# A change to a kernel

A Trainium2 kernel in Tile. Each change is traced through the code before it is run; then its result is given, and at the end why.

## The inputs

From the reference program:

~~~python
D_MODEL = 1024
BATCH = 1
SEQ = 512
DEPTH = 2
HEAD_DIM = 64
CONV_CH = 256
CONV_WIDTH = 3
HGRN_HEADS = 4
HGRN_DK = 64
HGRN_DV = 64
HGRN_QK = HGRN_HEADS * HGRN_DK
HGRN_WIDTH = HGRN_HEADS * HGRN_DV
CHUNK = 64
FOX_HEADS = 8
FOX_WIDTH = FOX_HEADS * HEAD_DIM
Q_BLOCK = 128
MIX_WIDTH = CONV_CH + HGRN_WIDTH + FOX_WIDTH
MIX_IN_SIZES = (CONV_CH, CONV_CH, CONV_CH,
                HGRN_QK, HGRN_QK, HGRN_WIDTH, HGRN_WIDTH,
                FOX_WIDTH, FOX_WIDTH, FOX_WIDTH, FOX_HEADS)
MIX_IN = sum(MIX_IN_SIZES)
D_FF = 2816
EPS = 1e-6
MASK_VALUE = -1e30
kernel_name = "hybrid_parallel_conv_hgrn2_fox_macaron"
_drawn_inputs = setup_inputs
def setup_inputs(seed: int = 0) -> dict:
    key = jax.random.key(seed)
    ks = jax.random.split(key, 17)
    nrm = jax.random.normal
    f32 = jnp.float32
    return {
        "x": nrm(ks[0], (BATCH, SEQ, D_MODEL), f32),
        "ffn1_norm": 1.0 + 0.02 * nrm(ks[1], (DEPTH, D_MODEL), f32),
        "ffn1_w_in": nrm(ks[2], (DEPTH, D_MODEL, 2 * D_FF), f32) * D_MODEL ** -0.5,
        "ffn1_w_out": nrm(ks[3], (DEPTH, D_FF, D_MODEL), f32) * D_FF ** -0.5,
        "mix_norm": 1.0 + 0.02 * nrm(ks[4], (DEPTH, D_MODEL), f32),
        "w_mix_in": nrm(ks[5], (DEPTH, D_MODEL, MIX_IN), f32) * D_MODEL ** -0.5,
        "conv_w": nrm(ks[6], (DEPTH, CONV_WIDTH, CONV_CH), f32) * CONV_WIDTH ** -0.5,
        "hgrn_lb_logits": nrm(ks[7], (DEPTH, HGRN_QK), f32),
        "hgrn_out_gain": 1.0 + 0.02 * nrm(ks[8], (DEPTH, HGRN_DV), f32),
        "fox_q_gain": 1.0 + 0.02 * nrm(ks[9], (DEPTH, HEAD_DIM), f32),
        "fox_k_gain": 1.0 + 0.02 * nrm(ks[10], (DEPTH, HEAD_DIM), f32),
        "fox_f_bias": 2.0 + 0.5 * nrm(ks[11], (DEPTH, FOX_HEADS), f32),
        "w_mix_out": nrm(ks[12], (DEPTH, MIX_WIDTH, D_MODEL), f32) * MIX_WIDTH ** -0.5,
        "ffn2_norm": 1.0 + 0.02 * nrm(ks[13], (DEPTH, D_MODEL), f32),
        "ffn2_w_in": nrm(ks[14], (DEPTH, D_MODEL, 2 * D_FF), f32) * D_MODEL ** -0.5,
        "ffn2_w_out": nrm(ks[15], (DEPTH, D_FF, D_MODEL), f32) * D_FF ** -0.5,
    }
def setup_inputs(seed=0):
    import zlib
    import numpy as np
    out = dict(_drawn_inputs(seed))
    spreads = {}
    factors = {'ffn1_norm': 3.086,
     'hgrn_out_gain': 6.995,
     'fox_q_gain': 8.0,
     'fox_k_gain': 8.0,
     'ffn2_norm': 5.439}
    for name, (base, spread) in spreads.items():
        noise = np.random.default_rng([zlib.crc32(name.encode()), seed]).standard_normal(out[name].shape)
        drawn = base * np.exp(spread * noise) if base else spread * noise
        out[name] = __import__('jax').numpy.asarray(drawn.astype(out[name].dtype))
    for name, factor in factors.items():
        out[name] = (out[name] * factor).astype(out[name].dtype)
    return out
~~~

## The kernel

This version passes the check below. Parts that the changes do not touch are left out, as marked.

~~~python
from contextlib import ExitStack
import concourse.bass as bass
import concourse.tile as tile
from concourse import mybir
from concourse._compat import with_exitstack
from concourse.masks import make_identity
F32 = mybir.dt.float32
F32R = mybir.dt.float32r
BF16 = mybir.dt.bfloat16
U8 = mybir.dt.uint8
I32 = mybir.dt.int32
AF = mybir.ActivationFunctionType
ALU = mybir.AluOpType
AX = mybir.AxisListType
LNEXP = "natural_log_exp_and_others"
SILU = "silu_and_others"
NOSYNC = mybir.DependencyInfo(mybir.DependencyClass.NoSync, mybir.DependencyReason.DATA)
BANKS = {"mm": 3, "sc": 2, "pt": 2, "po": 1}
LOOK, LAG = 3, 1
P = 128
T = 512
D = 1024
DEPTH = 2
KD = D // P
FF = 2816
NFF = FF // P
CHUNKS = ((0, 8), (8, 8), (16, 6))
ORDER_IN = ("P1", "P2", "P6", "P5", "P7", "P3", "P4")
ORDER_OUT = ("P2", "P1", "P5", "P6", "P7", "P3", "P4")
LEAD = 3
AHEAD_LOAD, AHEAD_SUM = 4, 4
FIRST = 6
SKEW_HELD, SKEW_MOVING = 16, 48
EPS = 1e-6
CH = 64
NCH = T // CH
HD = 64
NH = 8
C_X, C_B, C_C, H_Q, H_F, H_I, H_G = (256 * i for i in range(7))
F_Q, F_K, F_V, F_F = 1792, 2304, 2816, 3328
NEGATIVE = ("P1", "P7", "P4")
SUM = {
    "P2": (1, 0), "P1": (0, 0), "P5": (0, 0), "P6": (0, 0), "P7": (0, 1), "P3": (1, 1), "P4": (0, 0),
}
def plan(covered):
# ... lines 46 to 54 left out
    at = {s: n for n, s in enumerate(seq)}
    N = len(seq)
    todo, lives, loose = {n: [] for n in range(-1, N)}, [], []
    def when(n, rank, *what):
        todo[max(n, -1)].append((rank, what))
    def between(a, b, *what):
        loose.append((max(a, 0), max(b, 0), what))
# ... lines 62 to 128 left out
class Trunk:
    def __init__(self, ctx, tc):
# ... lines 131 to 133 left out
        self.const = ctx.enter_context(tc.tile_pool(name="const", bufs=1))
        self.res = ctx.enter_context(tc.tile_pool(name="res", bufs=1))
        self.wp = ctx.enter_context(tc.tile_pool(name="wp", bufs=1))
        self.ps = ctx.enter_context(
            tc.tile_pool(name="ps", bufs=1, space=bass.MemoryType.PSUM)
        )
        self.ident = self.const.tile([P, P], F32, tag="ident", name="ident")
        make_identity(nc, self.ident)
        self.ones_mean = self.const.tile([P, P], F32, tag="ones_mean", name="ones_mean")
        nc.vector.memset(self.ones_mean, 1.0 / D)
        self.epsc = self.const.tile([P, 1], F32, tag="epsc", name="epsc")
        nc.vector.memset(self.epsc, EPS)
        self.xT = self.res.tile([P, KD, T], F32, tag="xT", name="xT")
# ... lines 147 to 151 left out
    def build_consts(self, scratch):
        nc = self.nc
        c = self.const
        self.ones_r = c.tile([1, 1], F32, tag="ones_r", name="ones_r")
        nc.vector.memset(self.ones_r, 1.0)
        self.ones_blk = c.tile([P, P], F32, tag="ones_blk", name="ones_blk")
# ... lines 158 to 160 left out
        self.heads2 = c.tile([P, 2], F32, tag="heads2", name="heads2")
        nc.vector.memset(self.heads2, 0.0)
        for h in range(2):
            nc.vector.memset(self.heads2[64 * h : 64 * h + 64, h : h + 1], 1.0)
        self.smask = c.tile([P, T], F32, tag="smask", name="smask")
        nc.vector.memset(self.smask, 1.0)
        nc.vector.memset(self.smask.rearrange("p (c t) -> p c t", t=CH)[:, :, 0:1], 0.0)
        self.identb = c.tile([P, P], BF16, tag="identb", name="identb")
        nc.vector.tensor_copy(self.identb, self.ident)
        self.utri = c.tile([P, T], F32R, tag="utri", name="utri")
        self.maskb = c.tile([P, P], BF16, tag="maskb", name="maskb")
        self.lmask = c.tile([P, 6, P], U8, tag="lmask", name="lmask")
        ft = scratch(I32)[:, :P]
        pt = scratch(I32)[:, :P]
        nc.gpsimd.iota(ft, pattern=[[1, P]], base=0, channel_multiplier=0)
        nc.gpsimd.iota(pt, pattern=[[0, P]], base=0, channel_multiplier=1)
        ftf = scratch(F32)[:, :P]
        ptf = scratch(F32)[:, :P]
        nc.vector.tensor_copy(ftf, ft)
        nc.vector.tensor_copy(ptf, pt)
        x = scratch(I32)[:, :P]
        nc.vector.tensor_tensor(x, ft, pt, op=ALU.bitwise_xor)
        xf = scratch(F32)[:, :P]
        nc.vector.tensor_copy(xf, x)
        later = scratch(F32)[:, :P]
        nc.vector.tensor_tensor(later, ftf, ptf, op=ALU.is_gt)
        a = scratch(F32)[:, :P]
        b = scratch(F32)[:, :P]
        for l in range(1, 7):
# ... lines 190 to 192 left out
            nc.vector.tensor_mul(self.lmask[:, l - 1, :], a, later)
        nc.vector.tensor_scalar(self.maskb, later, scalar1=-1e30, scalar2=None, op0=ALU.mult)
        nc.vector.tensor_tensor(self.utri[:, :P], ftf, ptf, op=ALU.is_ge)
        of = scratch(F32)[:, P:]
        nc.vector.memset(of, 1.0)
        nc.vector.tensor_copy(self.utri[:, P:], of)
    def n(self, s):
        self.uid += 1
        return f"{s}_{self.uid}"
    def bank(self, tag):
        return self.ps.tile([P, T], F32, tag=tag, name=self.n(tag), bufs=BANKS[tag])
    def next4(self):
        self.ntog += 1
        return [self.bank(t) for t in (("mm", "mm", "mm", "po"), ("sc", "sc", "pt", "pt"))[self.ntog % 2]]
    def table(self, name):
        p = self.nc.scalar.preload_act_table_set(name)
        for user in self.tab_users:
            self.tc.add_manual_dep(p.ins, user, NOSYNC, reason="table order")
        self.tab_users = []
        self.tab = p.ins.name
    def act(self, out, in_, func, **kw):
        i = self.nc.scalar.activation(out, in_, func, **kw)
        if self.tab is not None:
            self.tc.add_manual_dep(i.ins, self.tab, NOSYNC, reason="table order")
        self.tab_users.append(i.ins.name)
        return i
    def follow(self, engine, i):
        if engine in self.chain:
            self.tc.add_manual_dep(i.ins, self.chain[engine], NOSYNC, reason="given order")
        self.chain[engine] = i.ins.name
    def granule(self, parts, kk, ahead=True, skew=0, keep=False):
        nc = self.nc
        c = sum(ap.shape[1] for ap in parts)
        st = self.wp.tile([P, 1024], F32, tag="st", name=self.n("st"), bufs=2)
        s3 = st[:, : kk * c].rearrange("p (k c) -> p k c", k=kk)
        at = 0
# ... lines 229 to 236 left out
    def parted(self, src, pieces=1, skew=0, keep=False):
        nc = self.nc
        n = src.shape[1]
        hl = self.wp.tile([P, 2 * 1024 + 64], F32R, tag="hl", name=self.n("hl"), bufs=3)
        hh, ll = (hl[:, a + skew : a + skew + n] for a in (0, 1024))
# ... lines 242 to 249 left out
        return hh, ll
    def mm3(self, acc, ah, al, bh, bl, first, last, parted=False, keep=False):
        nc = self.nc
        n = bh.shape[-1]
# ... lines 254 to 264 left out
    def stream(self, *args, **kw):
        for _ in self.stream_steps(*args, **kw):
            pass
# ... lines 268 to 300 left out
    def xact(self, k):
        return self.xh[k], self.xl[k]
    def begin_norm(self, gain_ap):
        nc = self.nc
        self.gain = self.const.tile([P, KD], F32, tag="gain", name=self.n("gain"), bufs=2)
        nc.sync.dma_start(self.gain, gain_ap.rearrange("(k p) -> p k", p=P))
        self.sqacc = None
    def norm_part(self, j, pool, xj=None, part=None):
# ... lines 309 to 311 left out
        if part != 1:
            x2 = self.res.tile([P, 2, T], F32R, tag=f"x{j}", name=self.n("x2"))
# ... lines 314 to 323 left out
        if j == 0:
            self.sqacc = self.res.tile([P, T], F32, tag="sqa", name=self.n("sqa"))
            nc.scalar.activation(self.sqacc, xj, AF.Square)
        else:
            sq = pool.tile([P, T], F32, tag=self.tt, name=self.n("sq"), bufs=self.tb)
            nc.scalar.activation(sq, xj, AF.Square)
            nc.vector.tensor_add(self.sqacc, self.sqacc, sq)
    def rsqrt(self, out, v, r, t, keep=False):
        nc = self.nc
        A, V = ((lambda i, e=e: self.follow(e, i)) if keep else (lambda i: i) for e in "av")
        A(self.act(t, r, AF.Square))
        V(nc.vector.scalar_tensor_tensor(out=t, in0=v, scalar=EPS, in1=t, op0=ALU.add, op1=ALU.mult))
        V(nc.vector.tensor_scalar(t, t, scalar1=-0.5, scalar2=1.5, op0=ALU.mult, op1=ALU.add))
        V(nc.vector.tensor_mul(out, r, t))
    def end_norm(self, bank, pool, keep=False):
        nc = self.nc
        nc.tensor.matmul(bank, self.ones_mean, self.sqacc, start=True, stop=True)
        r = pool.tile([P, T], F32, tag=self.tt, name=self.n("nr"), bufs=self.tb)
        t = pool.tile([P, T], F32, tag=self.tt, name=self.n("nt"), bufs=self.tb)
        self.table(LNEXP)
        A = (lambda i: self.follow("a", i)) if keep else (lambda i: i)
        A(self.act(r, bank, AF.Ln, bias=self.epsc))
        A(self.act(r, r, AF.Exp, scale=-0.5))
        self.inv = self.res.tile([P, T], F32, tag="inv", name=self.n("inv"))
        self.rsqrt(self.inv, bank, r, t, keep)
    def ffn(self, w_in, w_out, next_gain, covered, begin=None, out=None):
        nc = self.nc
        tc = self.tc
        with tc.tile_pool(name=self.n("ffn"), bufs=1) as fp:
# ... lines 353 to 376 left out
                def parts(k, kk, dg=dg):
                    r = slice((f0 + k) * P, (f0 + k + kk) * P)
                    return [w_out[r, dg * 512 : (dg + 1) * 512]]
# ... lines 380 to 405 left out
    def cover(self, fp, w_in, covered, begin, then):
# ... lines 407 to 409 left out
        for f in range(0, covered, 2):
            banks = self.next4()
            def parts(k, kk, f=f):
                r = slice(k * P, (k + kk) * P)
                return [w_in[r, f * P : (f + 2) * P], w_in[r, FF + f * P : FF + (f + 2) * P]]
            opening = f == 0
            def norm():
                self.end_norm(self.bank("pt" if self.ntog % 2 == 0 else "po"), fp)
                self.xparts = self.halves_of_x(fp)
                for _ in range(2 if begin is not None else 7):
                    next(self.xparts)
# ... lines 421 to 426 left out
            if opening and begin is not None:
                nt = iter(["xh4", "xl4", "xh5", "xl5", "xh6", "xl6", "r2", "r3", "r4", "r5"])
                self.build_consts(lambda dt: fp.tile([P, T], dt, tag=next(nt), name=self.n("c")))
                self.lower_bounds(logits, fp.tile([P, T], F32, tag="g1", name=self.n("lb"), bufs=2))
# ... lines 431 to 438 left out
            def finish(i, f=f, banks=banks):
                self.finish(fp, f, i, banks[2 * i], banks[2 * i + 1], f + 2 == covered)
# ... lines 441 to 444 left out
    def finish(self, fp, f, i, pg, pu, keep):
        self.values(fp, f, i, *self.clear(fp, pg, pu, keep), keep)
    def clear(self, fp, pg, pu, keep):
        nc = self.nc
        gi = fp.tile([P, T], F32, tag="g2", name=self.n("gi"), bufs=2)
        ui = fp.tile([P, T], F32, tag="u2", name=self.n("ui"), bufs=2)
        A, V = ((lambda i, e=e: self.follow(e, i)) if keep else (lambda i: i) for e in "av")
        V(nc.vector.tensor_mul(gi, pg, self.inv))
        V(nc.vector.tensor_mul(ui, pu, self.inv))
        A(self.act(gi, gi, AF.Silu))
        return gi, ui
    def values(self, fp, f, i, gi, ui, keep):
        V = (lambda i: self.follow("v", i)) if keep else (lambda i: i)
        a, k = divmod(f + i, 4)
        for b in range(2):
            V(self.hidden(self.quarter(fp, 0, a, b)[:, k, :], *(t[:, 256 * b : 256 * b + 256] for t in (gi, ui)), a != b))
    def enter(self, fp, w_in, then):
        nc = self.nc
        H = T // 2
        A, V = (lambda i, e=e: self.follow(e, i) for e in "av")
        def stream(f, banks, given):
            def parts(k, kk):
                r = slice(k * P, (k + kk) * P)
                return [w_in[r, f * P : (f + 2) * P], w_in[r, FF + f * P : FF + (f + 2) * P]]
            return self.stream_steps(
                [(bk, slice(c, c + P), None) for bk, c in zip(banks, (0, 256, 128, 384))],
                parts, self.xact, KD, given=given,
            )
        ba = self.next4()
        first = stream(0, ba, lambda k: k == KD - 2)
        for _ in range(4):
# ... lines 476 to 479 left out
        self.ngain = self.const.tile([P, KD], F32, tag="ngain", name=self.n("ngain"))
        A(nc.scalar.activation(self.ngain, self.gain, AF.Copy, scale=-1.0))
# ... lines 482 to 487 left out
        def quarter(a, b):
            X[a, b] = t = fp.tile([P, 4, H], F32, tag=f"r{2 + 2 * a + b}", name=self.n("xn"))
            for k in range(4):
                i = 4 * a + k
                V(nc.vector.scalar_tensor_tensor(
                    out=t[:, k, :], in0=self.xT[:, i, b * H : (b + 1) * H],
                    scalar=(self.gain if a == b else self.ngain)[:, i : i + 1],
                    in1=self.inv[:, b * H : (b + 1) * H], op0=ALU.mult, op1=ALU.mult,
                ))
        def high(name):
            c = ORDER_IN.index(name)
            src, other = X[SUM[name]], name in NEGATIVE
            hi, lo = (
                fp.tile([P, 4, H], F32R, tag=f"x{w}{c}", name=self.n("xc")) for w in "hl"
# ... lines 502 to 504 left out
            def low():
                V(nc.vector.scalar_tensor_tensor(
                    out=lo, in0=src, scalar=-1.0, in1=hi, op0=ALU.mult, op1=ALU.subtract
                ) if other else nc.vector.tensor_sub(lo, src, hi))
            lows[name] = low
        def add(x, y):
            V(nc.vector.tensor_add(X[x], X[x], X[y]))
        def both(name):
            high(name)
            lows[name]()
        def row():
            next(second)
            next(second, None)
        cleared = {}
        def clear(f, i):
            banks = bb if f else ba
            cleared[f, i] = self.clear(fp, banks[2 * i], banks[2 * i + 1], True)
        def values(f, i):
            self.values(fp, f, i, *cleared.pop((f, i)), True)
# ... lines 524 to 561 left out
    def quarter(self, fp, c, a, b):
        if (c, a, b) not in self.hq:
            self.hq[c, a, b] = fp.tile(
                [P, 4, T // 2], F32, tag=f"r{('0123', '4512')[c][2 * a + b]}", name=self.n("hq")
            )
        return self.hq[c, a, b]
    def hidden(self, out, g, u, other):
        if other:
            return self.nc.vector.scalar_tensor_tensor(
                out=out, in0=g, scalar=-1.0, in1=u, op0=ALU.mult, op1=ALU.mult
            )
        return self.nc.vector.tensor_mul(out, g, u)
    def halves_of_x(self, fp):
        nc = self.nc
        H = T // 2
        self.ngain = self.const.tile([P, KD], F32, tag="ngain", name=self.n("ngain"))
        nc.scalar.activation(self.ngain, self.gain, AF.Copy, scale=-1.0)
        X = {}
        for a, b in ((0, 0), (1, 0), (1, 1), (0, 1)):
            X[a, b] = t = fp.tile([P, 4, H], F32, tag=f"r{2 + 2 * a + b}", name=self.n("xn"))
# ... lines 582 to 591 left out
        def part(name):
            c = ORDER_IN.index(name)
            src = q(*SUM[name])
            hi, lo = (
                fp.tile([P, 4, H], F32R, tag=f"x{w}{c}", name=self.n("xc")) for w in "hl"
            )
            self.two(hi, lo, src, name in NEGATIVE)
            self.xc[name] = hi, lo
# ... lines 600 to 609 left out
        yield part("P4")
    def two(self, hi, lo, src, other):
        nc = self.nc
        if other:
            return (
                nc.scalar.activation(hi, src, AF.Copy, scale=-1.0),
                nc.vector.scalar_tensor_tensor(
                    out=lo, in0=src, scalar=-1.0, in1=hi, op0=ALU.mult, op1=ALU.subtract
                ),
            )
        return nc.scalar.copy(hi, src), nc.vector.tensor_sub(lo, src, hi)
    def halved(self, fp, w_in, w_out, covered):
        nc = self.nc
        H = T // 2
        seq, steps = plan(covered)
        A, V, G, S = (lambda i, e=e: self.follow(e, i) for e in "avgs")
        raw, sums, parts, mov = {}, {}, {}, {}
        def src(u, q):
            kind, w = u
            if kind == "I":
                r, c, v = (q % 2) * 512, (q // 2) * FF + w * P, w_in
            else:
                r, c, v = (CHUNKS[w[0]][0] + 4 * (q % 2)) * P, (q // 2) * 512 + w[1] * 256, w_out
            return v[r : r + 512, c : c + 2 * P].rearrange("(k p) c -> p k c", p=P)
        def load(u, q, tag):
            raw[u, q] = t = self.res.tile([P, 4, 2 * P], F32, tag=f"x{tag}", name=self.n("w"))
            S(nc.sync.dma_start(t, src(u, q)))
        def add(u, q, q2):
            G(nc.gpsimd.dma_start(raw[u, q], src(u, q2), accum_op=ALU.add))
        def total(u, name):
            q = lambda i: raw[u, i]
            if name == "S2" and u[0] == "I":
                sums[u] = fp.tile([P, 4, 2 * P], F32, tag="S", name=self.n("S"), bufs=2)
            t, a, b, op = {
                "S1": lambda: (q(2), q(2), q(3), ALU.add),
                "S2": lambda: (sums.get(u, q(2)), q(2), q(0), ALU.add),
                "S3": lambda: (q(0), sums[u], q(3), ALU.subtract),
                "S4": lambda: (q(1), q(1), sums[u], ALU.add),
            }[name]()
            V(nc.vector.tensor_tensor(t, a, b, op=op))
        def prepare(kind, w, p):
# ... lines 651 to 657 left out
            hl = self.wp.tile([P, 2 * 1024 + 64], F32R, tag="hl", name=self.n("hl"), bufs=3)
# ... lines 659 to 662 left out
        def moving(c, p):
            hi, lo = (
                fp.tile([P, 4, H], F32R, tag=f"m{w}", name=self.n("m"), bufs=2) for w in "hl"
            )
            a, v = self.two(hi, lo, self.quarter(fp, c, *SUM[p]), p in NEGATIVE)
            A(a), V(v)
            mov[c, p] = hi, lo
        def total_hidden(c, x, y):
            x, y = (self.quarter(fp, c, *q) for q in (x, y))
            V(nc.vector.tensor_add(x, x, y))
        def add_second(u):
            G(nc.gpsimd.dma_start(raw[u, 1], sums[u], accum_op=ALU.add))
# ... lines 675 to 678 left out
        def product(u, p, bank, start, stop, parted):
            hi, lo = parts.pop((u, p))
            xh, xl = self.xc[p] if u[0] == "I" else mov[u[1][0], p]
            for i in range(2):
                acc, c = bank[:, i * H : (i + 1) * H], slice(i * P, (i + 1) * P)
                for k in range(4):
                    self.mm3(
                        acc, hi[:, k, c], lo[:, k, c], xh[:, k, :], xl[:, k, :],
                        start and i == 0 and k == 0, stop and i == 1 and k == 3,
                        parted and i == 0 and k == 0, True,
                    )
        tmp = lambda tag: fp.tile([P, T], F32, tag=tag, name=self.n(tag), bufs=2)
        pair = lambda t: t.rearrange("p (i t) -> p i t", i=2)
        tags = {0: (0, 3), 1: (5, 1), 2: (4, 2)}
        self.hh, self.hl = [], []
        names = (("mm", "mm", "mm", "po"), ("sc", "sc", "pt", "pt"))
        def run(n):
            for name, args in steps[n]:
                do[name](*args)
        u = seq[0][:2]
        for q in (2, 0, 3, 1):
            raw[u, q] = t = fp.tile(
# ... lines 701 to 718 left out
        def bank(kind):
            used[kind] += 1
            return self.bank(names[ring[kind]][(used[kind] - 1) % 4])
        for n, (kind, w, p) in enumerate(seq):
# ... lines 723 to 764 left out
            else:
# ... lines 766 to 773 left out
                else:
                    q = (w - CHUNKS[c][0]) // 2
                    y = fp.tile([P, 2, T], F32, tag="S", name=self.n("y"), bufs=2)
                    V(nc.vector.tensor_mul(y[:, :, H:], pair(g2), pair(u2)))
                    V(nc.vector.tensor_mul(y[:, :, :H], pair(g1), pair(acc)))
                    hh, hl = (
                        fp.tile([P, 2, T], F32R, tag=f"r{t}", name=self.n("hh")) for t in tags[q]
# ... lines 781 to 792 left out
    def lower_bounds(self, logits, scratch):
        nc = self.nc
        used = 0
        def take(*shape):
            nonlocal used
            n = shape[0] * (shape[1] if len(shape) > 1 else 1)
            t = scratch[:, used : used + n]
            used += n
            return t.rearrange("p (l r) -> p l r", r=2) if len(shape) > 1 else t
# ... lines 802 to 818 left out
        self.lb = self.const.tile([P, DEPTH, 2], F32, tag="lb", name="lb")
        self.lb1 = self.const.tile([P, DEPTH, 2], F32, tag="lb1", name="lb1")
# ... lines 821 to 834 left out
        one = take(DEPTH, 2)
# ... lines 836 to 843 left out
    def mix(self, l, w, w_out, conv_w, out_gain, q_gain, k_gain, f_bias, next_gain):
        nc, tc = self.nc, self.tc
        FM2 = [slice(0, P), slice(P, 2 * P)]
        TOK = [slice(c, c + P) for c in (0, 128, 256, 384)]
        with tc.tile_pool(name=self.n("mix"), bufs=1) as mp:
            col = lambda name, n: mp.tile([P, n], F32, tag=name, name=self.n(name))
            pair = lambda p, tag, dt=F32: [
                p.tile([P, T], dt, tag=f"{tag}{i}", name=self.n(tag)) for i in range(2)
# ... lines 852 to 867 left out
            def cols(*spans):
                return lambda k, kk: [w[k * P : (k + kk) * P, a : a + n] for a, n in spans]
            def features_steps(spans, banks, mid=None):
                bs = [self.bank(t) for t in banks]
                yield from self.stream_steps(
                    [(b, c, None) for b, c in zip(bs, FM2)], cols(*spans), self.xact, KD, mid
                )
                return bs
            def features(*args):
                g = features_steps(*args)
                while True:
                    try:
                        next(g)
                    except StopIteration as e:
                        return e.value
            def tokens(a, banks=("mm", "mm")):
                bs = [self.bank(t) for t in banks]
                jobs = []
                for i in range(4):
                    acc = bs[i // 2][:, 256 * (i % 2) : 256 * (i % 2) + 256]
                    jobs.append((acc, slice(0, 256), TOK[i]) + ((False,) if i % 2 else ()))
                yield from self.stream_steps(jobs, cols((a, 256)), self.xact, KD)
                return bs
            with tc.tile_pool(name=self.n("hg"), bufs=1) as hp:
# ... lines 892 to 905 left out
                for i in range(4):
                    nc.tensor.matmul(
                        ib[:, i : i + 1], inv[0:1, TOK[i]], self.ones_r[0:1, 0:1],
                        start=True, stop=True,
                    )
                self.invc, self.inv2 = col("invc", 4), col("inv2", 4)
# ... lines 912 to 917 left out
                q2 = [mp.tile([P, 2, T], F32, tag=f"hy{i}", name=self.n("q2")) for i in range(2)]
                for i in range(2):
                    nc.vector.tensor_mul(q[i], bq[i], inv)
                    for hh in range(2):
                        r = slice(64 * hh, 64 * hh + 64)
                        nc.gpsimd.memset(q2[i][r, 1 - hh, :], 0.0)
                        nc.sync.dma_start(q2[i][r, hh, :], q[i][r, :])
                bv = [self.bank(t) for t in ("mm", "sc", "sc", "mm")]
                self.stream(
                    [(bv[i][:, :264], slice(0, 264), TOK[i]) for i in range(4)],
                    cols((H_I, 256), (F_F, 8)), self.xact, KD,
                )
                v = hp.tile([P, 4, 256], F32, tag="v", name=self.n("v"))
                zf = mp.tile([P, 4, NH], F32, tag="zf", name=self.n("zf"))
                for i in range(4):
                    nc.scalar.activation(
                        v[:, i, :], bv[i][:, :256], AF.Copy, scale=self.invc[:, i : i + 1]
                    )
                    nc.vector.scalar_tensor_tensor(
# ... lines 937 to 939 left out
                run = [self.hgrn(l, pr, hp, z[pr], q[pr], q2[pr], v, sg[pr], og) for pr in range(2)]
                half = [{}, {}]
                def projections():
                    for hf in range(2):
                        yield from self.fox_qkv(mp, hf, tokens, half)
                dense = projections()
                step = 0
                while run:
                    for g in list(run):
                        if next(g, "end") == "end":
                            run.remove(g)
                        step += 1
                        if step > 2:
# ... lines 953 to 956 left out
            with tc.tile_pool(name=self.n("at"), bufs=1) as ap_:
# ... lines 958 to 960 left out
                inv2 = ap_.tile([P, T], F32, tag="t", name=self.n("iv2"), bufs=self.tb)
                nc.scalar.activation(inv2, inv, AF.Square)
                def conv():
                    for i in range(2):
                        bx, bc = yield from features_steps(
                            [(C_X + i * P, P), (C_C + i * P, P)], ("mm", "mm")
                        )
                        self.conv_in(ap_, i, bx, bc, inv2, cw)
                    bb = yield from features_steps([(C_B, 256)], ("mm", "mm"))
                    for i in range(2):
                        self.conv_out(ap_, i, bb[i])
                def beside(attend, dense):
                    for n, _ in enumerate(attend):
                        if n >= 2:
                            next(dense, None)
                    for _ in dense:
                        pass
                self.begin_norm(next_gain)
                order = [2, 3, 4, 5, 0, 1, 6, 7]
                def rows(k0, a, n):
                    return lambda k, kk: [
                        w_out[order[k0 + k] * P : (order[k0 + k] + kk) * P, a : a + n]
                    ]
                def act(k0):
                    return lambda k: (self.yh[order[k0 + k]], self.yl[order[k0 + k]])
                def add(j, bank):
                    nc.vector.tensor_add(self.xT[:, j, :], bank, self.xT[:, j, :])
                def most():
                    for dg in range(4):
                        banks = [self.bank("mm") for _ in range(2)]
                        yield from self.stream_steps(
                            [(bk, c, None) for bk, c in zip(banks, FM2)],
                            rows(0, 256 * dg, 256), act(0), 6,
                        )
                        for i in range(2):
                            add(2 * dg + i, banks[i])
# ... lines 997 to 1009 left out
    def conv_in(self, pool, i, px, pc, inv2, cw):
        nc = self.nc
        u = pool.tile([P, T], F32, tag="t", name=self.n("cu"), bufs=self.tb)
        y = self.mp.tile([P, T], F32, tag=f"cyl{i}", name=self.n("cy"))
# ... lines 1014 to 1017 left out
        nc.scalar.activation(y, u, AF.Copy, scale=tap(2))
# ... lines 1019 to 1026 left out
    def conv_out(self, pool, i, pb):
        nc = self.nc
        y = self.cy[i]
        u = pool.tile([P, T], F32, tag="t", name=self.n("cu"), bufs=self.tb)
        nc.vector.tensor_mul(u, pb, self.inv)
        nc.vector.tensor_mul(u, y, u)
        self.yl[i] = self.mp.tile([P, T], F32R, tag=f"cyl{i}", name=self.n("cyl"))
        nc.scalar.copy(self.yh[i], u)
        nc.vector.tensor_sub(self.yl[i], u, self.yh[i])
    def hgrn(self, l, pr, hp, z, q, q2, v, sg, og):
        nc = self.nc
        tmp = lambda: hp.tile([P, T], F32, tag="t", name=self.n("t"), bufs=self.tb)
        own = lambda tag, shape: hp.tile(shape, F32, tag=f"{tag}{pr}", name=self.n(tag))
        lb, lb1 = self.lb[:, l, pr : pr + 1], self.lb1[:, l, pr : pr + 1]
        h, t, n = tmp(), tmp(), tmp()
        nc.vector.tensor_scalar(h, z, scalar1=0.0, scalar2=0.5, op0=ALU.min, op1=ALU.mult)
        nc.vector.tensor_sub(t, h, z)
        self.act(h, h, AF.Exp)
        self.act(n, t, AF.Exp)
        lk, b = own("lk", [P, 2, T]), own("b", [P, T])
        lf, k = lk[:, 0, :], lk[:, 1, :]
        nc.vector.scalar_tensor_tensor(out=lf, in0=n, scalar=lb, in1=h, op0=ALU.mult, op1=ALU.add)
        nc.vector.tensor_add(n, n, h)
# ... lines 1050 to 1076 left out
        qe = hp.tile([P, T], F32, tag=f"z{pr}", name=self.n("qe"))
# ... lines 1078 to 1080 left out
        U, dec, S = tmp(), tmp(), own("S", [P, HD, NCH])
        U3, dec3 = (a.rearrange("p (v c) -> p v c", c=NCH) for a in (U, dec))
        ub = [self.bank("pt") for _ in range(2)]
        for i in range(4):
            for par, hh in ((0, 0), (1, 1), (0, 1), (1, 0)):
                r = slice(CH * par, CH * par + CH)
                o = slice(64 * hh, 64 * hh + 64)
                nc.tensor.matmul(
                    ub[par][o, i * HD : (i + 1) * HD],
                    kt[r, i * P + 64 * hh : i * P + 64 * hh + 64],
                    v[r, i, pr * P + 64 * hh : pr * P + 64 * hh + 64], start=True, stop=True,
                )
        for par in range(2):
            nc.scalar.copy(
                U3[:, :, par::2], ub[par][:, :256].rearrange("p (i v) -> p v i", i=4)
            )
        nc.scalar.copy(dec3, dc.unsqueeze(1).to_broadcast([P, HD, NCH]))
        nc.vector.tensor_tensor_scan(
            S.rearrange("p v c -> p (v c)"), dec, U, 0.0, op0=ALU.mult, op1=ALU.add
        )
        yield
        A = own("A", [P, 2, 4, P])
        A8 = A.rearrange("p h i t -> p (h i) t")
        for lev in range(7):
            w = 2**lev // 2
            half = lambda a, i: a.rearrange("p (n two w) -> p n two w", two=2, w=w)[:, :, i, :]
            e = tmp()
            if lev < 2:
                if lev == 0:
                    nc.vector.tensor_mul(e, q, k)
                else:
                    self.act(half(e, 1), half(lf, 1), AF.Exp)
                    nc.vector.tensor_mul(half(e, 1), half(e, 1), half(q, 1))
                    nc.vector.tensor_mul(half(e, 0), half(e, 1), half(k, 0))
                sb = self.bank("sc")
                for i in range(4):
                    nc.tensor.matmul(
                        sb[:, i:8:4], e[:, i * P : (i + 1) * P], self.heads2, start=True, stop=True
                    )
                d = sb[:, :8].unsqueeze(2)
                if lev == 0:
                    nc.vector.tensor_mul(
                        A8, self.ident.unsqueeze(1).to_broadcast([P, 8, P]), d.to_broadcast([P, 8, P])
                    )
                else:
                    m = self.lmask[:, 0, 1::2].unsqueeze(1).to_broadcast([P, 8, P // 2])
                    nc.vector.copy_predicated(A8[:, :, 1::2], m, d.to_broadcast([P, 8, P // 2]))
                    S2 = own("lk", [P, NCH - 1, P])
                    for hh in range(2):
                        o = slice(64 * hh, 64 * hh + 64)
                        nc.gpsimd.memset(S2[o, :, 64 - 64 * hh : P - 64 * hh], 0.0)
                        nc.scalar.copy(
                            S2[o, :, o], S[o, :, : NCH - 1].rearrange("p v c -> p c v")
                        )
                yield
                continue
            n2 = T // (2 * w)
            ref = b.rearrange("p (n s) -> p n s", s=2 * w)[:, :, w - 1 : w].to_broadcast(
                [P, n2, w]
            )
            nc.vector.tensor_add(half(e, 0), half(kb, 0), ref)
            nc.vector.tensor_sub(half(e, 1), half(b, 1), ref)
            self.act(e, e, AF.Exp)
            e2 = tmp().rearrange("p (h t) -> p h t", h=2)
            nc.vector.tensor_mul(
                e2.rearrange("p h (n w) -> p h n w", w=w),
                half(e, 1).unsqueeze(1).to_broadcast([P, 2, n2, w]),
                q2.rearrange("p h (n two w) -> p h n two w", two=2, w=w)[:, :, :, 1, :],
            )
            sb = self.bank("sc")
            s2 = sb.rearrange("p (h t) -> p h t", h=2)
            for i in range(4):
                t = slice(64 * i, 64 * i + 64)
                nc.tensor.matmul(
                    s2[:, :, t], e[:, i * P : (i + 1) * P], e2[:, :, t], start=True, stop=True
                )
            nc.vector.copy_predicated(
                half(A.rearrange("p h i t -> p (h i t)"), 1).rearrange("p (g n) w -> p g n w", g=8),
                half(self.lmask[:, lev - 1, :], 1).unsqueeze(1).to_broadcast([P, 8, 64 // w, w]),
                sb.rearrange("p (g n w) -> p g n w", g=8, w=w),
            )
            yield
        ob = self.bank("po")
        for i in range(4):
            for hh in range(2):
                o = slice(64 * hh, 64 * hh + 64)
                nc.tensor.matmul(
                    ob[o, i * P : (i + 1) * P],
                    v[:, i, pr * P + 64 * hh : pr * P + 64 * hh + 64],
                    A[:, hh, i, :], start=i == 0, stop=False, skip_group_check=True,
                )
        for c in range(1, NCH):
            t = slice(c * CH, (c + 1) * CH)
            nc.tensor.matmul(
                ob[:, t], S2[:, c - 1, :], qe[:, t],
                start=False, stop=c == NCH - 1, skip_group_check=True,
            )
        o, sq, r, t = tmp(), tmp(), tmp(), tmp()
        nc.scalar.activation(sq, ob, AF.Square)
        nc.scalar.copy(o, ob)
        yield
        mb = self.bank("sc")
        nc.tensor.matmul(mb, self.ones_blk, sq, start=True, stop=True)
        self.act(r, mb, AF.Ln, bias=self.epsc)
        self.act(r, r, AF.Exp, scale=-0.5)
        self.rsqrt(r, mb, r, t)
        nc.vector.tensor_mul(o, o, r)
        nc.vector.scalar_tensor_tensor(out=o, in0=o, scalar=og, in1=sg, op0=ALU.mult, op1=ALU.mult)
        y = self.mp.tile([P, 2, T], F32R, tag=f"hy{pr}", name=self.n("hy"))
        self.yh[2 + pr], self.yl[2 + pr] = y[:, 0, :], y[:, 1, :]
        nc.scalar.copy(self.yh[2 + pr], o)
        nc.vector.tensor_sub(self.yl[2 + pr], o, self.yh[2 + pr])
    def fox_decay(self, mp, zf):
        nc = self.nc
        a = mp.tile([P, 4, NH], F32, tag="fa", name=self.n("fa"))
        lf = mp.tile([P, 4, NH], F32, tag="fl", name=self.n("fl"))
# ... lines 1197 to 1200 left out
        lh = mp.tile([P, 4, NH], F32R, tag="flh", name=self.n("flh"))
        ll = mp.tile([P, 4, NH], F32R, tag="fll", name=self.n("fll"))
# ... lines 1203 to 1211 left out
        self.negc = mp.tile([NH, 2, T], F32R, tag="negc", name=self.n("negc"))
# ... lines 1213 to 1217 left out
    def fox_qkv(self, mp, hf, tokens, half):
        nc = self.nc
        qk = mp.tile([P, 4, 4, 2, HD], F32, tag="qk", name=self.n("qk"), bufs=2)
        for w, a in enumerate((F_Q, F_K)):
            for bi, bank in enumerate((yield from tokens(a + 256 * hf, ("mm", "po" if w and not hf else "mm")))):
                src = bank.rearrange("p (i h d) -> p i h d", i=2, h=4)
                s8 = lambda tag: mp.tile([P, 2, 4], F32, tag=tag, name=self.n(tag), bufs=2)
# ... lines 1225 to 1235 left out
        V = mp.tile([P, 4, 4, 2, HD], F32R, tag="V", name=self.n("V"), bufs=2)
        for bi, bank in enumerate((yield from tokens(F_V + 256 * hf))):
# ... lines 1238 to 1245 left out
        half[hf] = qk, V
    def fox_prep(self, pool, h, qk, g):
        nc = self.nc
        tl = lambda p, tag: pool.tile([p, T], F32R, tag=tag, name=self.n(tag), bufs=2)
        QA, QB, KA, KB = tl(P, "QA"), tl(66, "QB"), tl(P, "KA"), tl(66, "KB")
# ... lines 1251 to 1270 left out
    def fox_attend(self, pool, hf, qkv, g):
        nc = self.nc
        qk, V = qkv
        tl = lambda tag, n: pool.tile([P, T], F32, tag=tag, name=self.n(tag), bufs=n)
        def scores(ops, i):
            QA, QB, KA, KB = ops
            c, n = slice(i * P, (i + 1) * P), (i + 1) * P
            sb = self.bank("sc")
            nc.tensor.matmul(sb[:, :n], QA[:, c], KA[:, :n], start=True, stop=False)
            nc.tensor.matmul(sb[:, :n], QB[:, c], KB[:, :n], start=False, stop=False)
            nc.tensor.matmul(sb[:, c], self.identb, self.maskb, start=False, stop=True)
            s1 = lambda tag: pool.tile([P, 1], F32, tag=tag, name=self.n(tag), bufs=3)
            nm, rs = s1("nm"), s1("rs")
            nc.vector.tensor_reduce(nm, sb[:, :n], axis=AX.X, op=ALU.max, negate=True)
            pb = tl("P", 3)
            self.act(pb[:, :n], sb[:, :n], AF.Exp, bias=nm, accum_out=rs)
            nc.vector.reciprocal(rs, rs)
            if i == 3:
                nc.scalar.activation(pb[:, :n], pb[:, :n], AF.Copy, scale=rs)
            else:
                nc.vector.tensor_scalar(pb[:, :n], pb[:, :n], scalar1=rs, scalar2=None, op0=ALU.mult)
            return pb
# ... lines 1293 to 1323 left out
        for n, (h, i) in enumerate(items):
# ... lines 1325 to 1330 left out
            if i % 2 == 0:
                PH, PL = (
                    pool.tile([P, 4, 2, P], F32R, tag=t_, name=self.n(t_), bufs=2)
# ... lines 1334 to 1348 left out
    def turn_x(self):
        nc = self.nc
        res, self.xo = [], []
        for h in range(2):
            for i in range(4):
# ... lines 1354 to 1359 left out
                o = self.res.tile([P, 2, T], F32, tag=f"x{4 * h + i}", name=self.n("xt"))
# ... lines 1361 to 1363 left out
        return res
    def open_x(self, x, gain, fp, k, loaded=False):
        if not loaded:
            if k == 0:
# ... lines 1368 to 1377 left out
    def open_rest(self, j, fp):
        self.nc.vector.tensor_copy(self.xT[:, j, :], self.xb[j])
        self.norm_part(j, fp, self.xb.pop(j), 1)
    def load_x(self, x, j, fp):
        nc = self.nc
        xs = fp.tile([P, T], F32, tag=f"x{'hl'[j % 2]}{j // 2}", name=self.n("xs"))
        xs = xs.rearrange("p (i d) -> p i d", i=4)
        nc.sync.dma_start(xs, x[0, :, j * P : (j + 1) * P].rearrange("(i p) d -> p i d", p=P))
        b = self.bank(("sc", "mm")[self.ntog % 2] if j % 4 < 3 else ("pt", "po")[self.ntog % 2])
        for i in range(4):
            nc.tensor.transpose(b[:, i * P : (i + 1) * P], xs[:, i, :], self.ident)
        return b
# ... lines 1390 to 1410 left out
_INS = [
# ... lines 1412 to 1415 left out
def kernel(**inputs):
# ... lines 1417 to 1421 left out
    for name in _INS:
        a = np.ascontiguousarray(inputs[name])
        arrays[f"in_{name}_dram"] = a
        args.append(
            nc.dram_tensor(
# ... lines 1427 to 1429 left out
    out = nc.dram_tensor("out_0_dram", (1, T, D), F32, kind="ExternalOutput").ap()
# ... lines 1431 to 1435 left out
~~~

## The check

Each version is built for the chip and then run in the instruction-level simulator with its race detector on. The run must end, and the outputs must be finite and agree with the reference within bounds. A version can fail by a data race, a semaphore race, a deadlock, NaN or inf, wrong values, a read of memory that it has not written, or a refusal by the build. The simulator fills memory that was never written with NaN and refuses most reads of bytes that still belong to an earlier tile. Tile gives a tile its slot at its first write; tiles of one tag take their slots in the order in which the code first writes them, while other ready work may be reordered; a deadlock over slots is found when the kernel is built.

## Change 1, to the kernel above

~~~diff
--- before.py
+++ after.py
@@ -158,10 +158,12 @@
         nc.vector.memset(self.ones_blk, 0.0)
         for h in range(2):
             nc.vector.memset(self.ones_blk[64 * h : 64 * h + 64, 64 * h : 64 * h + 64], 1.0 / 64)
-        self.heads2 = c.tile([P, 2], F32, tag="heads2", name="heads2")
-        nc.vector.memset(self.heads2, 0.0)
-        for h in range(2):
-            nc.vector.memset(self.heads2[64 * h : 64 * h + 64, h : h + 1], 1.0)
+        self.ones_c = c.tile([P, 1], F32, tag="ones_c", name="ones_c")
+        nc.vector.memset(self.ones_c, 1.0)
+        self.ident2 = c.tile([P, CH], F32, tag="ident2", name="ident2")
+        for par in range(2):
+            r = slice(CH * par, CH * par + CH)
+            nc.vector.tensor_copy(self.ident2[r, :], self.ident[r, r])
         self.smask = c.tile([P, T], F32, tag="smask", name="smask")
         nc.vector.memset(self.smask, 1.0)
         nc.vector.memset(self.smask.rearrange("p (c t) -> p c t", t=CH)[:, :, 0:1], 0.0)
@@ -169,7 +171,7 @@
         nc.vector.tensor_copy(self.identb, self.ident)
         self.utri = c.tile([P, T], F32R, tag="utri", name="utri")
         self.maskb = c.tile([P, P], BF16, tag="maskb", name="maskb")
-        self.lmask = c.tile([P, 6, P], U8, tag="lmask", name="lmask")
+        self.lmask = c.tile([P, 6, CH], U8, tag="lmask", name="lmask")
         ft = scratch(I32)[:, :P]
         pt = scratch(I32)[:, :P]
         nc.gpsimd.iota(ft, pattern=[[1, P]], base=0, channel_multiplier=0)
@@ -190,7 +192,9 @@
             nc.vector.tensor_scalar(a, xf, scalar1=float(2 ** (l - 1)), scalar2=None, op0=ALU.is_ge)
             nc.vector.tensor_scalar(b, xf, scalar1=float(2**l), scalar2=None, op0=ALU.is_lt)
             nc.vector.tensor_mul(a, a, b)
-            nc.vector.tensor_mul(self.lmask[:, l - 1, :], a, later)
+            for par in range(2):
+                r = slice(CH * par, CH * par + CH)
+                nc.vector.tensor_mul(self.lmask[r, l - 1, :], a[r, r], later[r, r])
         nc.vector.tensor_scalar(self.maskb, later, scalar1=-1e30, scalar2=None, op0=ALU.mult)
         nc.vector.tensor_tensor(self.utri[:, :P], ftf, ptf, op=ALU.is_ge)
         of = scratch(F32)[:, P:]
@@ -915,13 +919,8 @@
                     op0=ALU.mult, op1=ALU.mult,
                 )
                 bq = features([(H_Q, 256)], ("mm", "mm"))
-                q2 = [mp.tile([P, 2, T], F32, tag=f"hy{i}", name=self.n("q2")) for i in range(2)]
                 for i in range(2):
                     nc.vector.tensor_mul(q[i], bq[i], inv)
-                    for hh in range(2):
-                        r = slice(64 * hh, 64 * hh + 64)
-                        nc.gpsimd.memset(q2[i][r, 1 - hh, :], 0.0)
-                        nc.sync.dma_start(q2[i][r, hh, :], q[i][r, :])
                 bv = [self.bank(t) for t in ("mm", "sc", "sc", "mm")]
                 self.stream(
                     [(bv[i][:, :264], slice(0, 264), TOK[i]) for i in range(4)],
@@ -937,7 +936,7 @@
                         out=zf[:, i, :], in0=bv[i][:, 256:264], scalar=self.invc[:, i : i + 1],
                         in1=fb, op0=ALU.mult, op1=ALU.add,
                     )
-                run = [self.hgrn(l, pr, hp, z[pr], q[pr], q2[pr], v, sg[pr], og) for pr in range(2)]
+                run = [self.hgrn(l, pr, hp, z[pr], q[pr], v, sg[pr], og) for pr in range(2)]
                 half = [{}, {}]
                 def projections():
                     for hf in range(2):
@@ -1033,7 +1032,7 @@
         self.yl[i] = self.mp.tile([P, T], F32R, tag=f"cyl{i}", name=self.n("cyl"))
         nc.scalar.copy(self.yh[i], u)
         nc.vector.tensor_sub(self.yl[i], u, self.yh[i])
-    def hgrn(self, l, pr, hp, z, q, q2, v, sg, og):
+    def hgrn(self, l, pr, hp, z, q, v, sg, og):
         nc = self.nc
         tmp = lambda: hp.tile([P, T], F32, tag="t", name=self.n("t"), bufs=self.tb)
         own = lambda tag, shape: hp.tile(shape, F32, tag=f"{tag}{pr}", name=self.n(tag))
@@ -1099,8 +1098,20 @@
             S.rearrange("p v c -> p (v c)"), dec, U, 0.0, op0=ALU.mult, op1=ALU.add
         )
         yield
-        A = own("A", [P, 2, 4, P])
-        A8 = A.rearrange("p h i t -> p (h i) t")
+        A = own("A", [P, 2, 4, CH])
+        rows = [slice(CH * x, CH * x + CH) for x in range(2)]
+        tag = ("sc", "pt")[pr]
+        def scores(held, moving, n):
+            sb = [self.bank(tag) for _ in range(2)]
+            for i in range(4):
+                for hh, par in ((0, 0), (1, 1), (0, 1), (1, 0)):
+                    c = 2 * i + par
+                    nc.tensor.matmul(
+                        sb[hh][rows[par], i * n : (i + 1) * n],
+                        held[rows[hh], c * CH : (c + 1) * CH], moving(rows[hh], c),
+                        start=True, stop=True,
+                    )
+            return [x[:, : 4 * n] for x in sb]
         for lev in range(7):
             w = 2**lev // 2
             half = lambda a, i: a.rearrange("p (n two w) -> p n two w", two=2, w=w)[:, :, i, :]
@@ -1112,26 +1123,16 @@
                     self.act(half(e, 1), half(lf, 1), AF.Exp)
                     nc.vector.tensor_mul(half(e, 1), half(e, 1), half(q, 1))
                     nc.vector.tensor_mul(half(e, 0), half(e, 1), half(k, 0))
-                sb = self.bank("sc")
-                for i in range(4):
-                    nc.tensor.matmul(
-                        sb[:, i:8:4], e[:, i * P : (i + 1) * P], self.heads2, start=True, stop=True
-                    )
-                d = sb[:, :8].unsqueeze(2)
-                if lev == 0:
-                    nc.vector.tensor_mul(
-                        A8, self.ident.unsqueeze(1).to_broadcast([P, 8, P]), d.to_broadcast([P, 8, P])
-                    )
-                else:
-                    m = self.lmask[:, 0, 1::2].unsqueeze(1).to_broadcast([P, 8, P // 2])
-                    nc.vector.copy_predicated(A8[:, :, 1::2], m, d.to_broadcast([P, 8, P // 2]))
-                    S2 = own("lk", [P, NCH - 1, P])
-                    for hh in range(2):
-                        o = slice(64 * hh, 64 * hh + 64)
-                        nc.gpsimd.memset(S2[o, :, 64 - 64 * hh : P - 64 * hh], 0.0)
-                        nc.scalar.copy(
-                            S2[o, :, o], S[o, :, : NCH - 1].rearrange("p v c -> p c v")
+                for hh, d in enumerate(scores(e, lambda r, c: self.ones_c[r, :], 1)):
+                    n = CH >> lev
+                    d = d.unsqueeze(2).to_broadcast([P, 4, n])
+                    if lev == 0:
+                        nc.vector.tensor_mul(
+                            A[:, hh], self.ident2.unsqueeze(1).to_broadcast([P, 4, n]), d
                         )
+                    else:
+                        m = self.lmask[:, 0, 1::2].unsqueeze(1).to_broadcast([P, 4, n])
+                        nc.vector.copy_predicated(A[:, hh, :, 1::2], m, d)
                 yield
                 continue
             n2 = T // (2 * w)
@@ -1141,45 +1142,52 @@
             nc.vector.tensor_add(half(e, 0), half(kb, 0), ref)
             nc.vector.tensor_sub(half(e, 1), half(b, 1), ref)
             self.act(e, e, AF.Exp)
-            e2 = tmp().rearrange("p (h t) -> p h t", h=2)
+            e2 = tmp()[:, : T // 2]
             nc.vector.tensor_mul(
-                e2.rearrange("p h (n w) -> p h n w", w=w),
-                half(e, 1).unsqueeze(1).to_broadcast([P, 2, n2, w]),
-                q2.rearrange("p h (n two w) -> p h n two w", two=2, w=w)[:, :, :, 1, :],
-            )
-            sb = self.bank("sc")
-            s2 = sb.rearrange("p (h t) -> p h t", h=2)
-            for i in range(4):
-                t = slice(64 * i, 64 * i + 64)
+                e2.rearrange("p (n w) -> p n w", w=w), half(e, 1), half(q, 1)
+            )
+            sb = scores(e, lambda r, c: e2[r, 32 * c : 32 * c + 32], 32)
+            for hh in range(2):
+                nc.vector.copy_predicated(
+                    half(A[:, hh].rearrange("p i t -> p (i t)"), 1).rearrange(
+                        "p (g n) w -> p g n w", g=4
+                    ),
+                    half(self.lmask[:, lev - 1, :], 1).unsqueeze(1).to_broadcast(
+                        [P, 4, 32 // w, w]
+                    ),
+                    sb[hh].rearrange("p (g n w) -> p g n w", g=4, w=w),
+                )
+            yield
+        ob = [self.bank(tag) for _ in range(2)]
+        for c in range(1, NCH):
+            for hh in range(2):
                 nc.tensor.matmul(
-                    s2[:, :, t], e[:, i * P : (i + 1) * P], e2[:, :, t], start=True, stop=True
+                    ob[hh][rows[hh], c * CH : (c + 1) * CH], S[rows[hh], :, c - 1],
+                    qe[rows[hh], c * CH : (c + 1) * CH],
+                    start=c == 1, stop=False, skip_group_check=True,
                 )
-            nc.vector.copy_predicated(
-                half(A.rearrange("p h i t -> p (h i t)"), 1).rearrange("p (g n) w -> p g n w", g=8),
-                half(self.lmask[:, lev - 1, :], 1).unsqueeze(1).to_broadcast([P, 8, 64 // w, w]),
-                sb.rearrange("p (g n w) -> p g n w", g=8, w=w),
-            )
-            yield
-        ob = self.bank("po")
+        yield
         for i in range(4):
-            for hh in range(2):
-                o = slice(64 * hh, 64 * hh + 64)
+            for par, hh in ((0, 0), (1, 1), (0, 1), (1, 0)):
+                c = 2 * i + par
                 nc.tensor.matmul(
-                    ob[o, i * P : (i + 1) * P],
-                    v[:, i, pr * P + 64 * hh : pr * P + 64 * hh + 64],
-                    A[:, hh, i, :], start=i == 0, stop=False, skip_group_check=True,
+                    ob[par][rows[hh], c * CH : (c + 1) * CH],
+                    v[rows[par], i, pr * P + 64 * hh : pr * P + 64 * hh + 64],
+                    A[rows[par], hh, i, :], start=i == 0 and par != hh, stop=i == 3,
+                    skip_group_check=True,
                 )
-        for c in range(1, NCH):
-            t = slice(c * CH, (c + 1) * CH)
-            nc.tensor.matmul(
-                ob[:, t], S2[:, c - 1, :], qe[:, t],
-                start=False, stop=c == NCH - 1, skip_group_check=True,
-            )
         o, sq, r, t = tmp(), tmp(), tmp(), tmp()
-        nc.scalar.activation(sq, ob, AF.Square)
-        nc.scalar.copy(o, ob)
+        every = lambda a, c: a.rearrange("p (c t) -> p c t", t=CH)[:, c::2, :]
+        for hh in range(2):
+            f, mine, other = rows[hh], ob[hh], ob[1 - hh]
+            nc.scalar.copy(o[f, hh * CH :], mine[f, hh * CH :])
+            if hh:
+                nc.scalar.copy(o[f, :CH], other[f, :CH])
+            c = 1 + hh
+            nc.vector.tensor_add(every(o[f, :], c), every(o[f, :], c), every(other[f, :], c))
+        nc.scalar.activation(sq, o, AF.Square)
         yield
-        mb = self.bank("sc")
+        mb = self.bank("po")
         nc.tensor.matmul(mb, self.ones_blk, sq, start=True, stop=True)
         self.act(r, mb, AF.Ln, bias=self.epsc)
         self.act(r, r, AF.Exp, scale=-0.5)
~~~

### Trace

1. Hunks in order.
- `heads2` is replaced by `ones_c` [128,1] and `ident2` [128,64].
- `lmask` shrinks to [128,6,64] and is written per 64-partition half from the diagonal blocks `a[r, r]`, `later[r, r]`.
- `q2` with its memsets and DMAs is removed, and `hgrn` loses that argument.
- `A` becomes [128,2,4,64]. New `scores` takes two banks of `tag = ("sc", "pt")[pr]`.
- Levels 0 and 1 use `scores` with n=1. `S2` is removed.
- Levels 2 to 6: `e2` is [128,256], `scores` runs with n=32.
- Output: two banks `ob` of `tag`, state matmuls, a new `yield`, intra-chunk matmuls, a merge into `o`. `mb` moves to "po".

2. Constants. `ident2[p, j]` is 1 where j = p mod 64, both halves written. In a diagonal block, p xor f equals (p mod 64) xor (f mod 64), and `later` keeps its order, so `lmask[p, l-1, j]` is the old mask in chunk-local columns. Every two-input VectorE instruction has both inputs starting on the same partition (0 or 64). The only printed readers of `lmask` and `heads2` are in `hgrn`, and all are rewritten.

3. Removed blocks. Tag `hy{pr}` now holds only `y`, [128,2,512] of 4 bytes, the same slot size. `S2` reused tag `lk{pr}`; with it gone `lk` only keeps its own readers, the last printed one at level 1. `S` is now read late, by the state matmuls, from its own tag `S{pr}` with no later tile in the layer. Only waits disappear.

4. `scores` placement. For (hh, par) the operands start at partition 64·hh, so the row tile is hh, and the output starts at 64·par in `sb[hh]`. Each bank therefore sees one row tile only. The Trainium skill, "PSUM — Partial Sum Buffer", states that different row tiles must not write one bank at once, while different column tiles may. That is met. Trip i=0 writes chunk 0 to partitions 0–63 and chunk 1 to 64–127, columns 0..n. Trip i=3 writes chunks 6 and 7, columns 3n..4n. All 128 partitions × 4n columns are written before `x[:, : 4 * n]` is read. Each matmul has `start=True`, which clears bits but leaves data, and nothing accumulates.

5. Levels 0 and 1 values. With n=1, out[token, i] is the sum of `e` over head hh's 64 features, as `heads2` gave. Level 0 writes all of `A[:, hh]` = ident2 × d, shape [128,4,64], for both hh, so the predicated copies later land on written bytes. Level 1: n=32, `A[:, hh, :, 1::2]` is [128,4,32], the mask `lmask[:, 0, 1::2]` is 32 wide. The mask selects even s, t = s+1, and `half(e, 0)` holds exp(lf)·q of s+1 times k of s. The shapes and meaning agree.

6. Levels 2 to 6. `e2` has n2·w = 256 columns, 32 per chunk since 2w ≤ 64 divides the chunk, so `e2[r, 32c:32c+32]` is chunk c's later halves. For w=2 the destination has 256/4 = 64 groups, split g=4, n=16; the mask is [128,4,16,2]; the source 128 = 4·16·2. For w=32: 4 groups, n=1, mask [128,4,1,32], source 4·1·32. Both ends fit. The rows of `e` that are later-half tokens carry no k factor, and the mask discards them as before. The lines that give `kb` are left out.

7. Output accumulation, row tiles. State matmuls into `ob[hh]` use operands at partitions 64·hh. Intra matmuls into `ob[par]` use operands at 64·par. One row tile per bank again.

8. Written-bits in `ob[0]`, partitions 0–63 (head 0). c=1 has `start=True` and clears the bank on quadrants 0 and 1. c=2..7 find clear bits and overwrite columns 128..512. Then (par 0, hh 0) has `start=False`: i=0 writes columns 0..64, bits clear since the c=1 start, so it overwrites. i=1,2,3 add onto chunks 2, 4, 6. Does the `start=True` of (par 0, hh 1) at i=0 clear these bits? It writes partitions 64–127, and the same page says the cleared region covers only the quadrants written. Quadrants 0 and 1 are untouched. Partitions 64–127 of `ob[0]` then hold head 1's intra terms for chunks 0, 2, 4, 6, each overwriting.

9. `ob[1]`. Partitions 64–127 hold state terms for chunks 1..7, and (1,1) adds intra terms on chunks 1, 3, 5, 7; chunk 0 is never written there. Partitions 0–63 get head 0's intra terms for chunks 1, 3, 5, 7, opened by `start=True` at i=0. `skip_group_check=True` is on every one of these matmuls.

10. Merge. hh=0: `o[0:64, 0:]` copies `ob[0]`, all eight chunks written. c=1 adds chunks 1, 3, 5, 7 of `ob[1][0:64]`, exactly those written. hh=1: `o[64:128, 64:]` copies chunks 1..7 of `ob[1]`, skipping the unwritten chunk 0, and `o[f, :CH]` takes chunk 0 from `ob[0]`. c=2 adds chunks 2, 4, 6 of `ob[0]`. Every chunk gets its intra term once and its state term once for c ≥ 1. Each add has one PSUM input only. ScalarE and VectorE share banks here; Tile orders two engines on one bank within a tile.

11. Operands. `S[rows[hh], :, c - 1]` is an fp32 stationary [64,64] with element step 8, partition = key feature, free = v, the same content as the old `S2[o, c-1, o]`. Is a stepped stationary legal? The Trainium skill, "TensorE: Matmul & The Clock Gate", speaks of column steps for weight loads and asks that tile positions match start partitions of 0/32/64/96; 0 and 64 do. It states nothing specific on a stepped fp32 stationary, so this stays a small build risk.

12. Slots. "sc" and "pt" have two banks each, and each `scores` takes both, with readers written before the `yield`. `ob` is held across the new `yield`. Does anything take that tag between? pr=0 holds "sc": pr=1 uses "pt", `tokens` uses "mm" and "po", and `mb` left "sc" for "po". Earlier, `ub` of pr=0 on "pt" is read before its `yield`. `mb` on the single "po" bank is written and read within one segment. Could it fall inside the `tokens(..., ("mm", "po"))` stream, whose readers follow later yields? That happens only for w=1, hf=0, the second of six streams. The old `ob` took "po" one round before `mb` and passed; the new `mb` comes two rounds later than that, further from that early stream. The pacing lines 953–956, lines 1050–1076 and `stream_steps` are left out.

13. Tag "t". The count of `tmp()` tiles per segment is unchanged. The order of first writes changes to `o` then `sq`, and none is held across the new `yield`. `o` and `sq` live across the following `yield` as before. SBUF use falls.

14. Weighing. No certain fault was found. The riskiest new access is the `start=False` write to chunk 0 of `ob[0]` and the accumulation beside a second start in the same bank; it is closed by `start=c == 1` and by the second start writing other quadrants. The residual risks are a build refusal of the stepped stationary, then a slot cycle on "po" in unseen pacing. The version is expected to pass.

Verdict before the run: it passes the check (chance of passing: 77 in 100).

### Result

The version passed the check. It also gave the right result on a Trainium2 chip.

## Why change 1 passed

A near version failed with a data race:

~~~text
PsumBankConflict: PSUM bank conflict (core 0): PE WRITE(sc_617_5200) and the earlier PE WRITE(sc_617_5200) both use PSUM bank 1, partitions 64-95, and nothing orders them: the earlier instruction is PE instruction #3432 and engine PE is only synchronized with PE instructions through #3413. PSUM collision: two Tensor Engine matmuls from different row tiles (stationary operands at SBUF partitions 64 and 0, tiling mode 64x64) write the same PSUM bank quadrant (partitions 64-127 and 64-127) without ordering. The PE array runs different row tiles of one tiling mode concurrently; on trn2 this is NRT error 1004 (PSUM_COLLISION) at 4 or more fp32 columns per matmul and silently wrong sums at 1-2 col [cut]
~~~

From that version to this one:

~~~diff
--- before.py
+++ after.py
@@ -1160,34 +1160,31 @@
             yield
         ob = [self.bank(tag) for _ in range(2)]
-        def states(crossed):
-            for i in range(4):
-                for hh in range(2):
-                    par = hh ^ crossed
-                    c = 2 * i + par
-                    if c:
-                        nc.tensor.matmul(
-                            ob[par][rows[hh], i * CH : (i + 1) * CH], S[rows[hh], :, c - 1],
-                            qe[rows[hh], c * CH : (c + 1) * CH],
-                            start=bool(crossed) and i == hh, stop=not crossed and i == 3,
-                            skip_group_check=True,
-                        )
-        states(1)
+        for c in range(1, NCH):
+            for hh in range(2):
+                nc.tensor.matmul(
+                    ob[hh][rows[hh], c * CH : (c + 1) * CH], S[rows[hh], :, c - 1],
+                    qe[rows[hh], c * CH : (c + 1) * CH],
+                    start=c == 1, stop=False, skip_group_check=True,
+                )
         yield
         for i in range(4):
             for par, hh in ((0, 0), (1, 1), (0, 1), (1, 0)):
+                c = 2 * i + par
                 nc.tensor.matmul(
-                    ob[par][rows[hh], i * CH : (i + 1) * CH],
+                    ob[par][rows[hh], c * CH : (c + 1) * CH],
                     v[rows[par], i, pr * P + 64 * hh : pr * P + 64 * hh + 64],
-                    A[rows[par], hh, i, :], start=i == 0 and par == hh,
-                    stop=i == 3 and par != hh, skip_group_check=True,
+                    A[rows[par], hh, i, :], start=i == 0 and par != hh, stop=i == 3,
+                    skip_group_check=True,
                 )
-        states(0)
         o, sq, r, t = tmp(), tmp(), tmp(), tmp()
-        chunks = lambda a, par: a.rearrange("p (i c t) -> p i c t", c=2, t=CH)[:, :, par, :]
-        for out, func in ((sq, AF.Square), (o, AF.Copy)):
-            for par in range(2):
-                nc.scalar.activation(
-                    chunks(out, par), ob[par][:, : T // 2].rearrange("p (i t) -> p i t", t=CH), func
-                )
+        every = lambda a, c: a.rearrange("p (c t) -> p c t", t=CH)[:, c::2, :]
+        for hh in range(2):
+            f, mine, other = rows[hh], ob[hh], ob[1 - hh]
+            nc.scalar.copy(o[f, hh * CH :], mine[f, hh * CH :])
+            if hh:
+                nc.scalar.copy(o[f, :CH], other[f, :CH])
+            c = 1 + hh
+            nc.vector.tensor_add(every(o[f, :], c), every(o[f, :], c), every(other[f, :], c))
+        nc.scalar.activation(sq, o, AF.Square)
         yield
         mb = self.bank("po")
~~~

The easiest break was the two `ob` banks. TensorE must not write one PSUM bank quadrant from two row tiles of one tiling mode unordered; the message and the Trainium skill, "PSUM — Partial Sum Buffer", both say so. The AWS wording in the skill covers the whole bank, the message only the quadrant; this version meets both.

The bank index follows the operands' partitions: `ob[hh]` takes `S[rows[hh], :, c - 1]`, and `ob[par]` takes `v[rows[par], ...]`.

In the near version, `states(1)` with hh=1 has par=0, so it wrote `ob[0]`, partitions 64–127, from a stationary at partition 64. The intra matmul (par 0, hh 1) wrote the same partitions from a stationary at partition 0. That fits the message's "partitions 64 and 0" on `sc_617_5200`, tag "sc" being pr=0's. This pair is likely; the message names no source line.

The original kernel used one `ob` bank safely because `v[:, i, ...]` and the zero-padded `S2` spanned all 128 partitions, and its `ub[par]` already kept one row tile per bank.

The split leaves each head's terms in two banks. `start=c == 1` and `start=i == 0 and par != hh` open each 64-partition half once, and `nc.scalar.copy(o[f, hh * CH :], ...)` skips chunk 0 of `ob[1]`, never written.

The trace in hindsight. Step 7 decided it: "One row tile per bank again", the property the near version lacked. Steps 8 to 10 closed the written-bits and the merge.

Step 12 rested on left-out pacing lines and partly on the old `ob` having passed; step 6 on the unseen `kb`. No step checked that levels 2 to 6 now read `half(q, 1)` instead of `q2`, which keeps `q` alive longer under a tag that is left out.

The result settles that gap, the "po" slot cycle and step 11's doubt: the step-8 fp32 stationary `S[rows[hh], :, c - 1]` built, and the chip run gave right values.

To carry over. When full-height matmuls are split into 64-partition tiles, list for each PSUM bank the start partition of every writer's stationary operand. Accumulating terms from different row tiles of one tiling mode need separate banks or separate quadrants of a bank, merged after evacuation, or an explicit order between them.
